# A change to a kernel

A Trainium2 kernel in Tile. Each change is traced through the code before it is run; then its result is given, and at the end why.

## The inputs

From the reference program:

~~~python
D_MODEL = 1024
BATCH = 1
SEQ = 512
DEPTH = 2
A_HEADS = 8
A_HEAD_DIM = 64
A_V_DIM = 2 * A_HEAD_DIM
A_WIDTH = A_HEADS * A_V_DIM
B_HEADS = 8
B_QK_DIM = 64
B_V_DIM = 128
B_WIDTH = B_HEADS * B_V_DIM
CONV_WIDTH = 4
CHUNK = 64
Q_BLOCK = 128
ROPE_THETA = 10000.0
EPS = 1e-6
NEG_INIT = -1e30
SPLITS = (
    A_HEADS * 2 * A_HEAD_DIM,
    A_HEADS * 2 * A_HEAD_DIM,
    A_WIDTH,
    A_WIDTH,
    2 * B_HEADS * B_QK_DIM,
    B_WIDTH,
    B_HEADS,
    B_HEADS,
    B_WIDTH,
    B_WIDTH,
    D_MODEL,
    D_MODEL,
)
D_IN = sum(SPLITS)
kernel_name = 'hybrid_diffattn_mlstm_gated_block'
_drawn_inputs = setup_inputs
def setup_inputs(seed: int = 0) -> dict:
    key = jax.random.key(seed)
    ks = jax.random.split(key, 16)
    f32 = jnp.float32
    x = jax.random.normal(ks[0], (BATCH, SEQ, D_MODEL), f32)
    offsets = jax.random.randint(ks[1], (BATCH, 1), 0, 4096, dtype=jnp.int32)
    positions = (offsets + jnp.arange(SEQ, dtype=jnp.int32)[None, :]).astype(jnp.int32)
    norm_g = 1.0 + 0.02 * jax.random.normal(ks[2], (DEPTH, D_MODEL), f32)
    w_in = jax.random.normal(ks[3], (DEPTH, D_MODEL, D_IN), f32) * D_MODEL ** -0.5
    q_norm_g = 1.0 + 0.02 * jax.random.normal(ks[4], (DEPTH, A_HEAD_DIM), f32)
    k_norm_g = 1.0 + 0.02 * jax.random.normal(ks[5], (DEPTH, A_HEAD_DIM), f32)
    lambda_qk = 0.1 * jax.random.normal(ks[6], (DEPTH, 4, A_HEAD_DIM), f32)
    attn_norm_g = 1.0 + 0.02 * jax.random.normal(ks[7], (DEPTH, A_V_DIM), f32)
    w_out_a = jax.random.normal(ks[8], (DEPTH, A_WIDTH, D_MODEL), f32) * A_WIDTH ** -0.5
    conv_w = jax.random.normal(ks[9], (DEPTH, CONV_WIDTH, 2 * B_HEADS * B_QK_DIM), f32) * CONV_WIDTH ** -0.5
    conv_b = 0.02 * jax.random.normal(ks[10], (DEPTH, 2 * B_HEADS * B_QK_DIM), f32)
    igate_b = 0.1 * jax.random.normal(ks[11], (DEPTH, B_HEADS), f32)
    fgate_b = jnp.linspace(3.0, 6.0, B_HEADS, dtype=f32)[None, :] + 0.1 * jax.random.normal(ks[12], (DEPTH, B_HEADS), f32)
    mlstm_norm_g = 1.0 + 0.02 * jax.random.normal(ks[13], (DEPTH, B_V_DIM), f32)
    w_out_b = jax.random.normal(ks[14], (DEPTH, B_WIDTH, D_MODEL), f32) * B_WIDTH ** -0.5
    w_o = jax.random.normal(ks[15], (DEPTH, D_MODEL, D_MODEL), f32) * D_MODEL ** -0.5
    return {'x': x, 'positions': positions, 'norm_g': norm_g, 'w_in': w_in, 'q_norm_g': q_norm_g,
            'k_norm_g': k_norm_g, 'lambda_qk': lambda_qk, 'attn_norm_g': attn_norm_g, 'w_out_a': w_out_a,
            'conv_w': conv_w, 'conv_b': conv_b, 'igate_b': igate_b, 'fgate_b': fgate_b,
            'mlstm_norm_g': mlstm_norm_g, 'w_out_b': w_out_b, 'w_o': w_o}
def setup_inputs(seed=0):
    import zlib
    import numpy as np
    out = dict(_drawn_inputs(seed))
    spreads = {}
    factors = {'norm_g': 3.05,
     'q_norm_g': 8.0,
     'k_norm_g': 7.38,
     'attn_norm_g': 8.0,
     'conv_b': 7.973,
     'igate_b': 64.0,
     'mlstm_norm_g': 8.0}
    for name, (base, spread) in spreads.items():
        noise = np.random.default_rng([zlib.crc32(name.encode()), seed]).standard_normal(out[name].shape)
        drawn = base * np.exp(spread * noise) if base else spread * noise
        out[name] = __import__('jax').numpy.asarray(drawn.astype(out[name].dtype))
    for name, factor in factors.items():
        out[name] = (out[name] * factor).astype(out[name].dtype)
    return out
~~~

## The kernel

This version passes the check below. Parts that the changes do not touch are left out, as marked.

~~~python
import heapq
import math
from contextlib import ExitStack
import concourse.bass as bass
import concourse.tile as tile
from concourse import mybir
from concourse._compat import with_exitstack
F32 = mybir.dt.float32
F32R = mybir.dt.float32r
I32 = mybir.dt.int32
AF = mybir.ActivationFunctionType
ALU = mybir.AluOpType
AX = mybir.AxisListType
PSUM = bass.MemoryType.PSUM
DRAM = bass.MemoryType.DRAM
P = 128
S = 512
D = 1024
NT = S // P
KT = D // P
EPS = 1e-6
NEG = -1e30
MAGIC = 12582912.0
C_ID, C_MA, C_MD, C_IF, C_SEL = 0, 128, 256, 384, 416
C_N = 424
G_AN, G_MN, G_CW, G_CB, G_FB, G_IB = 0, 1, 2, 34, 42, 43
G_N = 44
B_QK, B_LAM, B_N = 0, 128, 384
TUNE = {
# ... lines 30 to 40 left out
    "a0": 23,
    "ap": 18,
    "a4": 4,
    "ml": (1, 10, 11, 11, 13, 28),
    "ahead": 3,
# ... lines 46 to 52 left out
    "pwait": 0.2,
    "wdiff": 3673.3,
    "wsp": 3,
    "wa": (0, 0, 1, 0),
    "wb": (8, 56, 3, 1),
    "wahead": 4,
    "kact": (0, 2),
# ... lines 60 to 79 left out
def piece_keys():
    keys = []
    for c in range(4):
        keys += [("qk", c, kk) for kk in range(4)]
    for n in ("av", "bv", "wo"):
        for c in range(2):
            keys += [(n, c, kk) for kk in range(4)]
    for n in ("az", "bqk", "bo", "bz", "ga", "gb", "woa", "wob"):
        keys += [(n, m) for m in range(8)]
    return keys
KEYS = piece_keys()
KIDX = {k: i for i, k in enumerate(KEYS)}
class Recorder:
    ACT_SET = {"Exp": (0, 6), "Tanh": (0,), "Ln": (6,), "Sin": (9,)}
    SET_NAME = {0: "exp_and_others", 6: "natural_log_exp_and_others", 9: "trig_and_small"}
    def __init__(self, tc):
        self.tc, self.nc = tc, tc.nc
        self.ops = []
        self.acc = {}
        self.tiles = {}
        self.rings = {}
        self.bank = {}
        self.regions = {}
        self.pe_time = 0.0
    class Engine:
        def __init__(self, rec, name, eng):
            self._r, self._n, self._e = rec, name, eng
        def __getattr__(self, fn):
            def call(*a, **k):
                self._r.add(self._n, self._e, fn, a, k)
            return call
    def engine(self, name, eng):
        return Recorder.Engine(self, name, eng)
    def tile(self, pool, bufs, shape, dt, tag, name):
        t = pool.tile(shape, dt, tag=tag, name=name)
        self.own(t, (id(pool), tag), bufs)
        return t
    def own(self, t, ring, bufs):
        r = self.rings.setdefault(ring, {"all": [], "bufs": bufs})
        r["all"].append(t.tensor.name)
        self.tiles[t.tensor.name] = {"ring": ring, "ops": []}
    def region(self, ap):
        t = ap.tensor
        pat = tuple((st, n) for st, n in ap.ap)
        k = (tuple(t.shape), ap.offset, pat)
        if k not in self.regions:
            free = math.prod(k[0][1:])
            p0, np_ = ap.offset // free, pat[0][1]
            off = [ap.offset % free]
            for st, n in pat[1:]:
                if st in (1, -1) and n > 32:
                    off = [o + st * i for o in off for i in list(range(0, n, 32)) + [n - 1]]
                elif st:
                    off = [o + st * i for o in off for i in range(n)]
            mask = quad = 0
            for o in off:
                mask |= 1 << (o >> 5)
            for q in range(p0 // 32, (p0 + np_ - 1) // 32 + 1):
                quad |= 1 << q
            self.regions[k] = quad, mask
        return (t.name,) + self.regions[k]
    def add(self, eng, e, fn, a, k):
        i = len(self.ops)
# ... lines 143 to 183 left out
        rows = None
# ... lines 185 to 188 left out
    def cost(eng, fn, a, k):
        def cols(ap):
            n = 1
            for x in list(ap.shape)[1:]:
                n *= x
            return n
        def ps(ap):
            return isinstance(ap, bass.AP) and ap.space == PSUM
        n = cols(a[0])
# ... lines 198 to 229 left out
    def rate(o):
        src = o["a"][1]
        if o["k"].get("accum_op") is not None:
            return 150.0
        return 175.0 if src.space != DRAM or src.tensor.name.startswith("rows") else 360.0
    LAT = {("ACT", "DVE"): 131, ("ACT", "PE"): 262, ("ACT", "ACT"): 153, ("DVE", "ACT"): 130, ("DVE", "PE"): 240, ("DVE", "DVE"): 127,
           ("PE", "ACT"): 197, ("PE", "DVE"): 196, ("PE", "PE"): 0}
    def schedule(self):
# ... lines 238 to 277 left out
        free = dict.fromkeys(engs, 0.0)
        rt = [0.0] * n
        end = [0.0] * n
        dma = 0.0
# ... lines 282 to 284 left out
        def admit(i):
            for t in ops[i]["tiles"]:
                if not t["live"]:
                    r = rings[t["ring"]]
                    if not r["free"] or r["next"][-1] != t["name"]:
                        return None
            s = rt[i]
            for t in ops[i]["tiles"]:
                if not t["live"]:
                    s = max(s, min(rings[t["ring"]]["free"])[0])
            return s
        todo = [i for i in range(n) if not left[i]]
        cand = dict.fromkeys(engs)
        while len(order) < n:
# ... lines 299 to 340 left out
            if e in at_rows:
                if o["rows"] != at_rows[e]:
                    s = max(s, free[e] + 115.0)
                at_rows[e] = o["rows"]
            if e == "ACT":
                sets = self.ACT_SET.get(self.func(o))
                if sets and table not in sets:
                    s = max(s, free[e] + 1283.0)
                    table = sets[0]
                    load = table
            free[e] = s + c
            end[i] = s + c
            if o["fn"] == "dma_start":
                size = 4.0
                for x in list(o["a"][0].shape):
                    size *= x
                go = s + c if e == "POOL" else s
                dma = max(dma, go) + size / self.rate(o)
                end[i] = max(dma, go) + 2000.0
            for t in o["tiles"]:
                r = rings[t["ring"]]
                if not t["live"]:
                    t["live"] = True
                    cand = dict.fromkeys(engs)
                    m = min(r["free"])
                    r["free"].remove(m)
                    t["old"] = m[1]
                    r["next"].pop()
                    t["rel"] = 0.0
                t["left"] -= 1
                t["rel"] = max(t["rel"], end[i] + 200.0)
                if not t["left"]:
                    r["free"].append((t["rel"], t["name"]))
                    cand = dict.fromkeys(engs)
            o["load"] = load
# ... lines 376 to 382 left out
        self.end = end
        return [i for _, _, i in order]
    @staticmethod
    def func(o):
        f = [str(x) for x in o["a"] if "ActivationFunctionType" in str(type(x))]
        return f[0].split(".")[-1] if f else "Copy"
    def lat(self, a, b):
        return self.LAT.get((a["eng"], b["eng"]), 130 if a["eng"] != "POOL" else 400)
    def issue(self):
        order = self.schedule()
        self.nc.scalar.preload_act_table_set(self.SET_NAME[6])
        for i in order:
            o = self.ops[i]
            if o["load"] is not None:
                self.tc.keep_in_program_order(self.nc.scalar.preload_act_table_set(self.SET_NAME[o["load"]]))
            self.tc.keep_in_program_order(getattr(o["e"], o["fn"])(*o["a"], **o["k"]))
@with_exitstack
def kernel_body(ctx, tc, x, pos, wp, wg, cst, par, pb, ngb, out):
# ... lines 401 to 403 left out
    class Pool:
        def __init__(self, name, bufs, space=None):
            kw = {} if space is None else {"space": space}
            self.p, self.bufs, self.n = ctx.enter_context(tc.tile_pool(name=name, bufs=bufs, **kw)), bufs, name
        def tile(self, shape, dt, name, tag=None, bufs=None):
            kw = {} if bufs is None else {"bufs": bufs}
            t = self.p.tile(shape, dt, tag=tag or name, name=name, **kw)
            rec.own(t, (self.n, tag or name), bufs or self.bufs)
            return t
# ... lines 413 to 416 left out
    s5 = Pool("s5", 4)
# ... lines 418 to 422 left out
    ps_tr = Pool("ps_tr", 1, PSUM)
    ps_av = Pool("ps_av", 1, PSUM)
    dram = Pool("dram", 1, DRAM)
    V, A, T = rec.engine("DVE", nc.vector), rec.engine("ACT", nc.scalar), rec.engine("PE", nc.tensor)
    SY = rec.engine("SP", nc.sync)
    G = rec.engine("POOL", nc.gpsimd)
    def t2(name, dt=F32):
        return s2.tile([P, S], dt, tag="s2", name=name)
    def t5(shape, name, dt=F32):
        return s5.tile(shape, dt, tag="s5", name=name)
    def small(n, name, dt=F32):
        return sm.tile([P, n], dt, tag=f"sm{n}", name=name)
    def split(hi, lo, src):
        A.copy(hi, src)
        V.tensor_tensor(lo, src, hi.bitcast(F32), ALU.subtract)
    def mm3(dst, ah, al, bh, bl, first, last, **kw):
        T.matmul(dst, ah, bh, start=first, stop=False, **kw)
        T.matmul(dst, ah, bl, start=False, stop=False, **kw)
        T.matmul(dst, al, bh, start=False, stop=last, **kw)
    xcur = big.tile([P, NT, D], F32, tag="big", name="x0")
    xv = x.rearrange("(t p) d -> p t d", p=P)
    ct = cp.tile([P, C_N], F32, name="ct")
    posi = cp.tile([P, NT], I32, name="posi")
    ng0 = qkp.tile([P, D], F32, tag="q2", name="ng0")
    pt = [cp.tile([P, G_N], F32, name=f"par{l}") for l in range(depth)]
    def late_loads():
        SY.dma_start(posi, pos)
        for l in range(depth):
            SY.dma_start(pt[l], par[l])
    ident = ct[:, C_ID : C_ID + P]
    mask_a = ct[:, C_MA : C_MA + P]
    mask_d = ct[:, C_MD : C_MD + P]
    ones = cp.tile([P, P], F32R, name="ones")
    V.memset(ones.bitcast(F32), 1.0)
    epsc = cp.tile([P, 1], F32, name="epsc")
    V.memset(epsc, EPS)
    eps64 = cp.tile([P, 1], F32, name="eps64")
    V.memset(eps64, 64 * EPS)
    lneps = cp.tile([P, 1], F32, name="lneps")
    V.memset(lneps, math.log(EPS))
    zeroc = cp.tile([P, 1], F32, name="zeroc")
    V.memset(zeroc, 0.0)
    rows = dram.tile([16, S], F32, name="rows")
    if TUNE["warm"]:
        pw = ps_acc.tile([P, S], F32, tag="acc", name="warm")
# ... lines 468 to 471 left out
    cosv = cp.tile([P, NT, 32], F32, name="cosv")
    sinv = cp.tile([P, NT, 32], F32, name="sinv")
    def rope_tables():
        NF = NT * 32
        def flat(t):
            return t.rearrange("p a b -> p (a b)")
# ... lines 478 to 480 left out
        for tt in range(NT):
# ... lines 482 to 492 left out
        for _ in range(3):
# ... lines 494 to 510 left out
    def at(t, fn):
        state["n"] += 1
        heapq.heappush(due, (t, state["n"], fn))
    def defer(dt, fn):
        at(state["t"] + dt, fn)
    def run_due():
        fn = heapq.heappop(due)[2]
        if fn() is False:
            at(state["t"] + 1, fn)
    def until(done):
        n = 0
        while not done():
            run_due()
            n += 1
            assert n < 20000
    def room(n):
        return state["q2"] + n <= TUNE["slots"]
    def take(n, keep=lambda: 0):
        until(lambda: room(n + keep()))
        state["q2"] += n
    def give(n):
        state["q2"] -= n
    def q2(name):
        return qkp.tile([P, 2, S], F32R, tag="q2", name=name)
    def q2w(name, dt=F32R):
        return qkp.tile([P, D], dt, tag="q2", name=name)
    def half_zero(name, r):
        t = q2(name)
        G.memset(t[64 * (1 - r) : 64 * (2 - r)].bitcast(F32), 0.0)
        return t
    x1d = dram.tile([S, D], F32, name="x1d")
    def layer_events(l):
        lam_init = 0.8 - 0.6 * math.exp(-0.3 * l)
        par_l = pt[l]
        st = {}
        xres = x if l == 0 else x1d
        last_layer = l == depth - 1
        def layer_consts():
            pbt = t2(f"pb{l}")[:, :B_N]
            SY.dma_start(pbt, pb[l])
            ctab = cp.tile([P, NT, 2, 64], F32, tag="ctab", name=f"ctab{l}")
            stab = cp.tile([P, NT, 2, 64], F32, tag="stab", name=f"stab{l}")
            for i in range(2):
                g = pbt[:, B_QK + 64 * i : B_QK + 64 * i + 64]
                f8 = 8.0 if i else 1.0
                for hf in range(2):
                    gh = g[:, 32 * hf : 32 * hf + 32]
                    go = g[:, 32 * (1 - hf) : 32 * (1 - hf) + 32]
                    V.scalar_tensor_tensor(ctab[:, :, i, 32 * hf : 32 * hf + 32], cosv, f8, gh.unsqueeze(1).to_broadcast([P, NT, 32]), ALU.mult, ALU.mult)
                    V.scalar_tensor_tensor(
                        stab[:, :, i, 32 * hf : 32 * hf + 32], sinv, -f8 if hf == 0 else f8, go.unsqueeze(1).to_broadcast([P, NT, 32]), ALU.mult, ALU.mult
                    )
            st["ctab"], st["stab"] = ctab, stab
            lq = t2(f"lq{l}")[:, :128]
            lamv = pbt[:, B_LAM : B_LAM + 256].rearrange("p (a b d) -> p a b d", a=2, b=2)
            V.tensor_tensor(lq.rearrange("p (a d) -> p a d", a=2), lamv[:, :, 0, :], lamv[:, :, 1, :], ALU.mult)
            ld = small(2, f"ld{l}")
            V.tensor_reduce(ld, lq.rearrange("p (a d) -> p a d", a=2), AX.X, ALU.add)
            A.activation(ld, ld, AF.Exp)
            ml = cp.tile([P, 2], F32, tag=f"ml{l}", name=f"ml{l}")
            V.memset(ml[:, 0:1], 1.0)
# ... lines 572 to 574 left out
            gc = cp.tile([P, 2], F32, tag=f"gc{l}", name=f"gc{l}")
# ... lines 576 to 578 left out
        def norm_in():
            st["hh"] = big.tile([P, KT, S], F32R, tag="hh", name=f"hh{l}")
            st["hl"] = big.tile([P, KT, S], F32R, tag="hl", name=f"hl{l}")
            st["ss"] = cp.tile([P, NT], F32, tag=f"ss{l}", name=f"ss{l}")
            if l == 0:
                st["ng"] = ng0
            else:
                take(1)
                st["ng"] = q2w(f"ng{l}", F32)
                SY.dma_start(st["ng"], ngb[l])
        def norm_stat(tt):
            st[("junk", tt)] = t5([P, D], f"junk{l}_{tt}")
            A.activation(st[("junk", tt)], state["x"][tt], AF.Square, accum_out=st["ss"][:, tt : tt + 1])
        def norm_scale(tt):
            rs = st["ss"][:, tt : tt + 1]
            A.activation(rs, rs, AF.Ln, scale=1.0 / D, bias=epsc)
            A.activation(rs, rs, AF.Exp, scale=-0.5)
            for hf in range(2):
                cs = slice(hf * S, (hf + 1) * S)
                V.scalar_tensor_tensor(st[("junk", tt)][:, cs], state["x"][tt][:, cs], rs, st["ng"][:, cs], ALU.mult, ALU.mult)
            if l:
                give(1)
        def norm_back(tt):
# ... lines 602 to 604 left out
            for hf in range(2):
                pst = (ps_tr if hf == 0 else ps_av).tile([P, 4, P], F32, tag="tr" if hf == 0 else "av", name=f"ht{l}_{tt}_{hf}")
# ... lines 607 to 614 left out
        def tok_piece(key, lhs, done):
            n, c, kk = key
            def run(wh, wl):
                if kk == 0:
                    st[("acc", n, c)] = [ps_acc.tile([P, S], F32, tag="acc", name=f"{n}{l}_{c}_{t}") for t in range(NT)]
# ... lines 620 to 630 left out
        def feat_piece(key, rhs, done):
            n, m = key
            def run(wh, wl):
                acc = ps_acc.tile([P, S], F32, tag="acc", name=f"{n}{l}_{m}")
                wh3 = wh.rearrange("p (k n) -> p k n", k=KT)
                wl3 = wl.rearrange("p (k n) -> p k n", k=KT)
                for k in range(KT):
                    bh, bl = rhs(k)
                    mm3(acc, wh3[:, k, :], wl3[:, k, :], bh, bl, k == 0, k == KT - 1)
                    if k % 2 and k < KT - 1:
                        yield
                done(m, acc)
                yield
            return ("P", key, run)
        def h_tok(k, tt):
            return st["hh"][:, k, tt * P : (tt + 1) * P], st["hl"][:, k, tt * P : (tt + 1) * P]
        def h_all(k):
            return st["hh"][:, k, :], st["hl"][:, k, :]
        def o_all(k):
            until(lambda: st.get("heads") == 8)
            return st["o", k][:, 0, :], st["o", k][:, 1, :]
        CHAIN = {"P1": "X", "P6": "X", "P7": "X", "P4": "X", "P5": "Y", "P3": "Y", "P2": "Z"}
        LEFT = {"P1": "A00", "P2": "A01", "P3": "S4", "P4": "A11", "P5": "S1", "P6": "S2", "P7": "S3"}
        def seven(name, lhs, out, over):
            loc = {}
            seq = TUNE["prods"].split()
            def post(prod, t):
                X, Y, Z = (loc.get(c) for c in "XYZ")
                if prod == "P1":
                    if t == 0:
                        take(1)
                        loc["s1"] = q2w(f"s1_{name}{l}", F32)
                    A.copy(loc["s1"][:, S * t : S * t + S], X[t])
                elif prod == "P5":
# ... lines 665 to 680 left out
            def piece(prod, a):
                def run(wh, wl):
                    c = CHAIN[prod]
                    first = prod in ("P1", "P5", "P2")
                    if first and a == 0:
                        loc[c] = [ps_acc.tile([P, S], F32, tag="acc", name=f"{name}{l}_{prod}_{t}") for t in range(2)]
# ... lines 687 to 699 left out
        def u_half(op, k, t):
            ts = slice(t * P, t * P + P)
            if op == "A00":
                return tuple(x[:, st["ui"][k], ts] for x in st["uA"])
            w, o = {"A01": ("uB", 0), "A11": ("uB", 256), "S4": ("uY", 0), "S1": ("uY", 256), "S3": ("uZ", 0), "S2": ("uZ", 256)}[op]
            i = st["ui"][k]
            return tuple(x[:, i % 2, o + t * P : o + t * P + P] for x in st[w, i // 2])
        def u_over(prod):
            give({"P1": 2, "P3": 4, "P7": 4, "P4": 4}.get(prod, 0))
        def qk_done(c, tt, acc):
            if tt == 0:
                names = ("qs0", "qs1", "ks0", "ks1")
                if c % 2 == 0:
                    until(lambda: c == 0 or st.get(("A", 1), 0) > 5)
                    xt = big.tile([P, 8, S], F32R, tag="big", name=f"qk{l}_{c}x")
# ... lines 715 to 720 left out
                st[("rq", c)] = cp.tile([P, NT, 8], F32, tag=f"rq{c % 2}", name=f"rq{l}_{c}")
# ... lines 722 to 725 left out
            if tt in TUNE["qsq"]:
                for i in range(8):
                    A.activation(sq[:, 64 * i : 64 * i + 64], acc[:, 64 * i : 64 * i + 64], AF.Square, accum_out=ss[:, i : i + 1])
            else:
                A.activation(sq, acc, AF.Square)
                V.tensor_reduce(ss, sq.rearrange("p (g d) -> p g d", d=64), AX.X, ALU.add)
            rq = t2(f"rot{l}_{c}_{tt}")
            r2 = sq
            a4 = acc.rearrange("p (i g d) -> p i g d", i=2, g=4)
            q4 = rq.rearrange("p (i g d) -> p i g d", i=2, g=4)
            s4 = r2.rearrange("p (i g d) -> p i g d", i=2, g=4)
            ctab, stab = st["ctab"], st["stab"]
            V.tensor_tensor(q4, a4, ctab[:, tt].unsqueeze(2).to_broadcast([P, 2, 4, 64]), ALU.mult)
            for hf in range(2):
                o = 32 * hf
                V.tensor_tensor(
                    s4[:, :, :, o : o + 32],
                    a4[:, :, :, 32 - o : 64 - o],
                    stab[:, tt, :, o : o + 32].unsqueeze(2).to_broadcast([P, 2, 4, 32]),
                    ALU.mult,
                )
            V.tensor_tensor(rq, rq, r2, ALU.add)
            st[("rot", tt % 2)] = rq
            if tt % 2 == 0:
                return
            both = st["qss"]
            rqv = st[("rq", c)][:, tt - 1 : tt + 1, :].rearrange("p a b -> p (a b)")
            y = small(16, f"qy{l}_{c}_{tt}")
            A.activation(y, both, AF.Ln, bias=eps64)
            A.activation(y, y, AF.Exp, scale=-0.5)
            t = small(16, f"qt{l}_{c}_{tt}")
            V.tensor_tensor(t, y, y, ALU.mult)
# ... lines 758 to 760 left out
            for t in (tt - 1, tt):
                qk_back(c, t, st[("rot", t % 2)])
        def qk_back(c, tt, rq):
            k3 = rq[:, 256:512].rearrange("p (g d) -> p g d", d=64)
            rk = st[("rq", c)][:, tt, 4:8].unsqueeze(2).to_broadcast([P, 4, 64])
            if tt in TUNE["kact"]:
                for g in range(4):
                    A.activation(k3[:, g, :], k3[:, g, :], AF.Copy, scale=st[("rq", c)][:, tt, 4 + g : 5 + g])
            else:
                V.tensor_tensor(k3, k3, rk, ALU.mult)
            def back():
                pst = ps_tr.tile([P, 4, P], F32, tag="tr", name=f"qkt{l}_{c}_{tt}")
                for g in range(4):
                    T.transpose(pst[:, g, :], rq[:, g * P : (g + 1) * P], ident)
                ts = slice(tt * P, (tt + 1) * P)
                q0, q1, k0, k1 = (t[:, :, ts] for t in st[("qs", c)])
                kl0, kl1 = (t[:, :, ts] for t in st[("kl", c)])
                L, H = slice(0, 64), slice(64, 128)
                for q, k, kl, a, b in ((q0, k0, kl0, L, H), (q1, k1, kl1, H, L)):
                    A.copy(q[a], pst[a, 0:2, :])
                    V.tensor_tensor(q[b], pst[a, 0:2, :], q[a].bitcast(F32), ALU.subtract)
                    A.copy(k[a], pst[a, 2:4, :])
                    A.copy(k[b], pst[a, 2:4, :])
                    V.tensor_tensor(kl[a], pst[a, 2:4, :], k[a].bitcast(F32), ALU.subtract)
                st[("qkn", c)] = tt + 1
            defer(TUNE["qkt"], back)
        def v_done(tag):
            def f(c, tt, acc):
                take(1)
                v = q2(f"{tag}{l}_{c}_{tt}")
                st[(tag, c, tt)] = v
                split(v[:, 0, :], v[:, 1, :], acc)
            return f
        def silu2(dst, acc, name):
            t = t2(name)
            A.activation(t, acc, AF.Tanh, scale=0.5)
            V.scalar_tensor_tensor(dst, t, 1.0, acc, ALU.add, ALU.mult)
        def az_done(m, acc):
            if m > 1:
                until(lambda: st.get(("A", m - 2), 0) > 9)
            g = gp.tile([P, S], F32, tag="gate", name=f"saz{l}_{m}")
            silu2(g, acc, f"taz{l}_{m}")
            st[("az", m)] = g
        def bo_done(m, acc):
            until(lambda: st.get(("A", 6 + m), 0) > 9 if m < 2 else st.get(("M", m - 2), 0) > 5)
            g = gp.tile([P, S], F32, tag="gate", name=f"sbo{l}_{m}")
            A.activation(g, acc, AF.Tanh, scale=0.5)
            st[("bg", m)] = g
        def bz_done(m, acc):
            z = t2(f"sbz{l}_{m}")
            silu2(z, acc, f"tbz{l}_{m}")
            g = st[("bg", m)]
            V.scalar_tensor_tensor(g, g, 1.0, z, ALU.add, ALU.mult)
            st[("bgd", m)] = True
        def ga_done(m, acc):
            if "ua" not in st:
                until(lambda: st.get(("A", 5), 0) > 5)
                st["ua"] = big.tile([P, 8, S], F32, tag="big", name=f"ua{l}")
            A.activation(st["ua"][:, m, :], acc, AF.Tanh, scale=0.5)
            st[("ua", m)] = st["ua"][:, m, :]
        def woa_done(m, acc):
            st["nwoa"] = st.get("nwoa", 0) + 1
            if st["nwoa"] == 8:
                give(8)
            ua = st[("ua", m)]
            V.scalar_tensor_tensor(ua, ua, 1.0, acc, ALU.add, ALU.mult)
        def gb_done(m, acc):
            if m < 2:
                until(lambda: st.get(("M", 6 + m), 0) > 5)
            g = gp.tile([P, S], F32, tag="gate", name=f"sgb{l}_{m}")
            A.activation(g, acc, AF.Tanh, scale=0.5)
            st[("gb", m)] = g
        def wob_done(m, acc):
            n = st["nu"] = st.get("nu", -1) + 1
            g, u = st[("gb", m)], st["ua"][:, m, :]
            V.scalar_tensor_tensor(g, g, 1.0, acc, ALU.add, ALU.mult)
            V.tensor_tensor(u, g, u, ALU.add)
            st["ud", m] = True
            if st.get(("ud", (m + 4) % 8)):
                st.setdefault("up", []).append(m % 4)
            if n == 7:
                give(8)
            while len(st.get("up", [])) > len(st.get("ui", {})) and (n == 7 or len(st.get("ui", {})) < 2):
                u_forms(st["up"][len(st.setdefault("ui", {}))])
        def u_forms(k):
# ... lines 846 to 854 left out
            L, H = slice(0, 256), slice(256, S)
# ... lines 856 to 887 left out
        def bqk_done(m, acc):
# ... lines 889 to 898 left out
            L, H = slice(0, 64), slice(64, 128)
            n = 2 * grp + pl
            def keep():
                return 0 if st.get("nwoa", 0) else 8 - st.get("heads", 0)
# ... lines 903 to 918 left out
        def gate_piece():
            def run(wh, wl):
                acc = ps_acc.tile([P, S], F32, tag="acc", name=f"gt{l}")
                w3 = wh.rearrange("p (k n) -> p k n", k=KT)
                for k in range(KT):
                    bh, bl = h_all(k)
                    T.matmul(acc, w3[:, k, :], bh, start=k == 0, stop=False)
                    T.matmul(acc, w3[:, k, :], bl, start=False, stop=k == KT - 1)
                    if k % 2 and k < KT - 1:
                        yield
                gates(acc)
                yield
            return ("P", "gate", run)
        def gates(acc):
            R = slice(0, 8)
# ... lines 934 to 939 left out
            def logsig():
                pst = ps_tr.tile([P, NT * 8], F32, tag="tr", name=f"gft{l}")
# ... lines 942 to 958 left out
                def rest():
                    lf = ps_tr.tile([P, S], F32, tag="tr", name=f"glf{l}")[R]
# ... lines 961 to 974 left out
                    def back():
                        pst = ps_tr.tile([P, NT, 8], F32, tag="tr", name=f"gct{l}")
                        for i in range(NT):
                            T.transpose(pst[:, i, :], iv[:, i * P : (i + 1) * P], ident[0:8, 0:8])
                        gcol = cp.tile([P, NT, 8], F32, tag="gcol", name=f"gcol{l}")
                        A.copy(gcol, pst)
                        st["gcol"] = gcol
# ... lines 982 to 986 left out
            def step(i):
                def f():
                    prev = st.get((name[0], name[1] - 1), len(fns))
                    if pos[0] != i or not need(i) or (i == 0 and name[1] and prev < TUNE["gate" + name[0]]):
                        return False
                    fns[i]()
                    pos[0] = i + 1
                    st[name] = i + 1
                return f
            for i, dt in enumerate(offs):
                at(t0 + dt, step(i))
        OFF = (0, 512, 1024, 896)
        def attn_head(h, t0):
            c, hl, g = h // 2, h % 2, h // 4
            loc = {}
            def qk(j):
                n = P * (j + 1)
                sc = ps_sc.tile([P, 2, S], F32, tag="sc", name=f"sc{l}_{h}_{j}")
                qs = slice(j * P, (j + 1) * P)
                q, k, kl = st[("qs", c)][0:2], st[("qs", c)][2:4], st[("kl", c)]
                for r in range(2):
                    T.matmul(sc[:, r, :n], q[r][:, hl, qs], k[r][:, hl, :n], start=True, stop=False)
                    T.matmul(sc[:, r, :n], q[r][:, hl, qs], kl[r][:, hl, :n], start=False, stop=True)
                if j == 3 and hl:
                    give(2 if c % 2 == 0 else 6)
                dg = sc[:, :, n - P : n]
                V.tensor_tensor(dg, dg, mask_a.unsqueeze(1).to_broadcast([P, 2, P]), ALU.add)
                mx = small(2, f"mx{l}_{h}_{j}")
                V.tensor_reduce(mx, sc[:, :, :n], AX.X, ALU.max)
                rq = st[("rq", c)][:, j, 2 * hl : 2 * hl + 2]
                V.scalar_tensor_tensor(mx, mx, -1.0, rq, ALU.mult, ALU.mult)
                p = t5([P, 2, S], f"p{l}_{h}_{j}")
                sums = small(2, f"sums{l}_{h}_{j}")
                for r in range(2):
                    A.activation(p[:, r, :n], sc[:, r, :n], AF.Exp, bias=mx[:, r : r + 1], scale=rq[:, r : r + 1], accum_out=sums[:, r : r + 1])
                V.reciprocal(sums, sums)
                V.tensor_tensor(sums, sums, st["ml"], ALU.mult)
                if j in TUNE["actp"]:
                    A.activation(p[:, 1, :n], p[:, 1, :n], AF.Copy, scale=sums[:, 1:2])
                else:
                    V.tensor_scalar(p[:, 1, :n], p[:, 1, :n], sums[:, 1:2], None, ALU.mult)
                V.scalar_tensor_tensor(p[:, 0, :n], p[:, 0, :n], sums[:, 0:1], p[:, 1, :n], ALU.mult, ALU.add)
                loc["p", j] = p
            def tr(j):
                if j == 0:
                    loc["uh"] = t5([P, 1280], f"uh{l}_{h}", F32R)
                    loc["ul"] = t5([P, 1280], f"ul{l}_{h}", F32R)
                pst = ps_tr.tile([P, 4, P], F32, tag="tr", name=f"ut{l}_{h}_{j}")
                for k in range(j + 1):
                    T.transpose(pst[:, k, :], loc["p", j][:, 0, k * P : (k + 1) * P], ident)
                uh, ul = (loc[n].rearrange("p (b c) -> p b c", c=P) for n in ("uh", "ul"))
                bs = slice(j, j + 3 * min(j, 2) + 1, 3)
                split(uh[:, bs, :], ul[:, bs, :], pst[:, : min(j, 2) + 1, :])
                if j == 3:
                    split(uh[:, 7, :], ul[:, 7, :], pst[:, 3, :])
            def av():
                loc["av"] = o = ps_av.tile([P, S], F32, tag="av", name=f"av{l}_{h}")
# ... lines 1044 to 1055 left out
            def fin():
                take(1)
                st["o", h] = q2(f"oa{l}_{h}")
                o = loc["av"]
                r = ms_back(loc["ms"], f"a{l}_{h}", None)
                V.scalar_tensor_tensor(r, o, st["gc"][:, 0:1], r, ALU.mult, ALU.mult)
                V.tensor_tensor(r, r, st[("az", h)], ALU.mult)
                split(st["o", h][:, 0, :], st["o", h][:, 1, :], r)
                st["heads"] = h + 1
            def msq():
                loc["ms"] = ms_front(loc["av"], f"a{l}_{h}", h in TUNE["foldA"])
# ... lines 1067 to 1069 left out
            def need(i):
                if i in (0, 1, 3, 5) and st.get(("qkn", c), 0) < (1, 2, 0, 3, 0, 4)[i]:
                    return False
                if i == 8 and (("av", g, 3) not in st or st.get(("A", h - 1), 10) < 10):
                    return False
                return not (i == 9 and (("az", h) not in st or not room(1)))
            chain(("A", h), t0, o, fns, need)
        def fold(a, name):
            L, H = slice(0, 64), slice(64, 128)
            b = t2(f"fb_{name}")[L]
            yield b
            hl = t2(f"fo_{name}", F32R)
            V.tensor_tensor(a[L], a[L], b, ALU.add)
            A.copy(hl[L], a[L])
            V.tensor_tensor(hl[H], a[L], hl[L].bitcast(F32), ALU.subtract)
            yield [hl]
        def hi_lo(a, name):
            sh, sl = t2(f"msh_{name}", F32R), t2(f"msl_{name}", F32R)
            split(sh, sl, a)
            return [sh, sl]
        def psum_over(dst, parts):
            for i, t in enumerate(parts):
                T.matmul(dst, ones, t, start=i == 0, stop=i == len(parts) - 1)
        def ms_front(o, name, folded):
            sq = t2(f"ms_{name}")
            if not folded:
                A.activation(sq, o, AF.Square)
                return sq, hi_lo(sq, name)
            f = fold(sq, name)
            A.activation(sq[0:64], o[0:64], AF.Square)
            A.activation(next(f), o[64:128], AF.Square)
            return sq, next(f)
        def ms_back(parts, name, add):
            sq, parts = parts
            ms = ps_tr.tile([P, S], F32, tag="tr", name=f"msp_{name}")
            psum_over(ms, parts)
            if add is None:
                A.activation(sq, ms, AF.Ln, scale=1.0 / P, bias=epsc)
            else:
                V.scalar_tensor_tensor(sq, ms, 1.0 / P, add, ALU.mult, ALU.add)
                A.activation(sq, sq, AF.Ln)
            A.activation(sq, sq, AF.Exp, scale=-0.5)
            return sq
        def ml_head(h, t0):
            grp, pl = h // 4, (h % 4) // 2
            loc = {}
            def decay():
                dd = t5([P, 1280], f"dd{l}_{h}")
                for i in range(NT):
                    n = S - P * i
                    SY.dma_start(dd[:, OFF[i] : OFF[i] + n], rows[h : h + 1, P * i :].to_broadcast([P, n]))
                for o in (0, 896):
                    n = 1024 if o == 0 else 256
                    dg = dd[:, o : o + n].rearrange("p (a b) -> p a b", a=2)[:, :, 0:P]
                    V.tensor_tensor(dg, dg, mask_d.unsqueeze(1).to_broadcast([P, 2, P]), ALU.add)
                for i in range(NT):
                    seg = dd[:, OFF[i] : OFF[i] + S - P * i]
                    A.activation(seg, seg, AF.Exp, bias=st["gcol"][:, i, h : h + 1])
                loc["dd"] = dd
            def expm():
                em = t2(f"em{l}_{h}")
                SY.dma_start(em, rows[8 + h : 9 + h, :].to_broadcast([P, S]))
                loc["em"] = em
            def sT(dst, i):
                q, k, ql = st[("mq", h // 2)], st[("mk", h // 2)], st[("mql", grp)]
                ks = slice(P * i, P * (i + 1))
                T.matmul(dst, k[:, h % 2, ks], q[:, h % 2, P * i :], start=True, stop=False)
                T.matmul(dst, k[:, h % 2, ks], ql[h % 2][:, pl, P * i :], start=False, stop=True)
            def scores():
                dd = loc["dd"]
                sc = ps_sc.tile([P, 2, S], F32, tag="sc", name=f"ms{l}_{h}")
                sT(sc[:, 0, :], 0)
                sT(sc[:, 1, 0:384], 1)
                sT(sc[:, 1, 384:512], 3)
                V.scalar_tensor_tensor(dd[:, 0:1024], sc.rearrange("p a b -> p (a b)"), 2.0**-5, dd[:, 0:1024], ALU.mult, ALU.mult)
            def scores2():
                dd = loc["dd"]
                sc = ps_sc.tile([P, 2, S], F32, tag="sc", name=f"ms2{l}_{h}")
# ... lines 1148 to 1157 left out
            def num():
                o = ps_av.tile([P, S], F32, tag="av", name=f"num{l}_{h}")
                loc["num"] = o
                den = ps_tr.tile([P, S], F32, tag="tr", name=f"den{l}_{h}")
# ... lines 1162 to 1188 left out
            def fin():
                take(1)
                st["o", h] = q2(f"ob{l}_{h}")
                o = loc["num"]
                assert ("bgd", h) in st
                r = ms_back(loc["ms"], f"b{l}_{h}", loc["dq"])
                V.scalar_tensor_tensor(r, o, st["gc"][:, 1:2], r, ALU.mult, ALU.mult)
                V.tensor_tensor(r, r, st[("bg", h)], ALU.mult)
                split(st["o", h][:, 0, :], st["o", h][:, 1, :], r)
                st["heads"] = h + 1
            def need(i):
                if i == 0 and "gcol" not in st:
                    return False
                if i == 2 and (("mq", h // 2) not in st or ("mk", h // 2) not in st):
                    return False
                if i == 4 and (("bv", grp, 3) not in st or st.get(("M", h - 1), 6) < 6 or st[("A", 7)] < 10):
                    return False
                if i == 5 and st.get("nwoa", 0) < 8:
                    return False
                return not (i == 5 and (("bgd", h) not in st or not room(1)))
            chain(("M", h), t0, TUNE["ml"], [decay, expm, scores, scores2, num, fin], need)
        def tok(n, c, lhs, done):
            return [tok_piece((n, c, kk), lhs, done) for kk in range(4)]
        def fp(n, m, rhs, done):
            return feat_piece((n, m), rhs, done)
        ps = {}
        for c in range(4):
            ps["qk%d" % c] = tok("qk", c, h_tok, qk_done)
        for c in range(2):
            ps["av%d" % c] = tok("av", c, h_tok, v_done("av"))
            ps["bv%d" % c] = tok("bv", c, h_tok, v_done("bv"))
        ps["wo"] = seven("wo", u_half, wo_out, u_over)
        for n, rhs, done in (("az", h_all, az_done), ("ga", h_all, ga_done), ("gb", h_all, gb_done), ("bo", h_all, bo_done), ("bz", h_all, bz_done),
                             ("bqk", h_all, bqk_done), ("woa", o_all, woa_done), ("wob", o_all, wob_done)):
            for m in range(8):
                ps["%s%d" % (n, m)] = [fp(n, m, rhs, done)]
        ps["gate"] = [gate_piece()]
        out_p = []
        for n in TUNE["order"].split():
            out_p += ps.pop(n)
        assert not ps, ps.keys()
        def norm(tt):
            if tt == 0:
                norm_in()
            norm_stat(tt)
            norm_scale(tt)
            norm_back(tt)
        def begin(t0):
            if l == 0:
                for tt in range(NT):
                    norm(tt)
            if l == 0:
                at(t0 + TUNE["lc"], lambda: (rope_tables(), layer_consts()))
            else:
                at(t0 + TUNE["lc"], layer_consts)
            for h in range(8):
                attn_head(h, t0 + TUNE["a0"] + TUNE["ap"] * h + (TUNE["a4"] if h > 3 else 0))
            for h in range(8):
                ml_head(h, t0 + TUNE["m0"] + TUNE["mp"] * h + (TUNE["m4"] if h > 3 else 0))
# ... lines 1248 to 1257 left out
    def source(l, n, kh, c, a):
        return wp[l, KIDX[n, c, 2 * kh + a]]
# ... lines 1260 to 1274 left out
    def way(i):
        key = pieces[i][1]
        if key == "gate" or key[0] == "seven" and key[2] not in ("P1", "P2", "P3"):
            return "s"
        for w in "ab":
            lo, hi, step, ph = TUNE["w" + w]
            if lo <= i % per < hi and i % step in ((ph,) if isinstance(ph, int) else ph):
                return w
        return "s"
    def wtile(name, dt):
        tag = name.rstrip("0123456789")
        return wpool.tile([P, 1024], dt, tag=tag, bufs=2 if tag == "wr" else 3, name=name)
    def src_of(i):
        l, key = pieces[i]
        if key == "gate":
            return wg[l]
        if key[0] == "seven":
            _, n, prod, a = key
            return source(l, n, *{"P1": (0, 0), "P2": (1, 0), "P3": (1, 1)}[prod], a)
        return wp[l, KIDX[key]]
# ... lines 1295 to 1314 left out
    def load_sums(i):
        if i < len(pieces) and pieces[i][1][0] == "seven" and pieces[i][1][2] in ("P5", "P7") and ("sum", i) not in loaded:
            l, (_, n, prod, a) = pieces[i]
            add_up(l, n, {"P5": "T1", "P7": "T3"}[prod], a)
            loaded["sum", i] = True
# ... lines 1320 to 1374 left out
        for _ in run(*ready[i]):
# ... lines 1376 to 1436 left out
_ORDER = ["x", "pos", "wp", "wg", "cst", "par", "pb", "ngb"]
def kernel(**inputs):
# ... lines 1439 to 1444 left out
    for name in _ORDER:
        a = laid[name]
        arrays[f"in_{name}_dram"] = a
        args.append(nc.dram_tensor(f"in_{name}_dram", a.shape, mybir.dt.from_np(a.dtype), kind="ExternalInput").ap())
    args.append(nc.dram_tensor("out_0_dram", (S, D), F32, kind="ExternalOutput").ap())
# ... lines 1450 to 1454 left out
~~~

## The check

Each version is built for the chip and then run in the instruction-level simulator with its race detector on. The run must end, and the outputs must be finite and agree with the reference within bounds. A version can fail by a data race, a semaphore race, a deadlock, NaN or inf, wrong values, a read of memory that it has not written, or a refusal by the build. The simulator fills memory that was never written with NaN and refuses most reads of bytes that still belong to an earlier tile. Tile gives a tile its slot at its first write; tiles of one tag take their slots in the order in which the code first writes them, while other ready work may be reordered; a deadlock over slots is found when the kernel is built.

## Change 1, to the kernel above

~~~diff
--- before.py
+++ after.py
@@ -53,6 +53,7 @@
     "pwait": 0.2,
     "wdiff": 3673.3,
     "wsp": 3,
+    "qq": 2,
     "wa": (0, 0, 1, 0),
     "wb": (8, 56, 3, 1),
     "wahead": 4,
@@ -124,6 +125,16 @@
         k = (tuple(t.shape), ap.offset, pat)
         if k not in self.regions:
             free = math.prod(k[0][1:])
+            if t.name.startswith("scr"):
+                off = [ap.offset]
+                for st, n in pat:
+                    off = [o + st * i for o in off for i in (range(n) if st > 1 else range(0, n, 32))]
+                quad = mask = 0
+                for o in off:
+                    quad |= 1 << o // free // 256
+                    mask |= 1 << o % free // 32
+                self.regions[k] = quad, mask
+                return (t.name,) + self.regions[k]
             p0, np_ = ap.offset // free, pat[0][1]
             off = [ap.offset % free]
             for st, n in pat[1:]:
@@ -356,7 +367,7 @@
                     size *= x
                 go = s + c if e == "POOL" else s
                 dma = max(dma, go) + size / self.rate(o)
-                end[i] = max(dma, go) + 2000.0
+                end[i] = max(dma, go) + (4000.0 if o["a"][1].tensor.name.startswith("rows") else 2500.0)
             for t in o["tiles"]:
                 r = rings[t["ring"]]
                 if not t["live"]:
@@ -439,6 +450,7 @@
         T.matmul(dst, ah, bh, start=first, stop=False, **kw)
         T.matmul(dst, ah, bl, start=False, stop=False, **kw)
         T.matmul(dst, al, bh, start=False, stop=last, **kw)
+    QW, QR = (SY, SY) if TUNE["qq"] == 0 else (G, SY) if TUNE["qq"] == 1 else (G, G)
     xcur = big.tile([P, NT, D], F32, tag="big", name="x0")
     xv = x.rearrange("(t p) d -> p t d", p=P)
     ct = cp.tile([P, C_N], F32, name="ct")
@@ -446,7 +458,8 @@
     ng0 = qkp.tile([P, D], F32, tag="q2", name="ng0")
     pt = [cp.tile([P, G_N], F32, name=f"par{l}") for l in range(depth)]
     def late_loads():
-        SY.dma_start(posi, pos)
+        for c in range(NT):
+            SY.dma_start(posi[32 * c : 32 * c + 32, :], pos.rearrange("(d t) c -> c d t", t=NT)[c])
         for l in range(depth):
             SY.dma_start(pt[l], par[l])
     ident = ct[:, C_ID : C_ID + P]
@@ -552,7 +565,7 @@
             stab = cp.tile([P, NT, 2, 64], F32, tag="stab", name=f"stab{l}")
             for i in range(2):
                 g = pbt[:, B_QK + 64 * i : B_QK + 64 * i + 64]
-                f8 = 8.0 if i else 1.0
+                f8 = 8.0 if i else -1.0
                 for hf in range(2):
                     gh = g[:, 32 * hf : 32 * hf + 32]
                     go = g[:, 32 * (1 - hf) : 32 * (1 - hf) + 32]
@@ -644,6 +657,8 @@
             return ("P", key, run)
         def h_tok(k, tt):
             return st["hh"][:, k, tt * P : (tt + 1) * P], st["hl"][:, k, tt * P : (tt + 1) * P]
+        def h_perm(k, tt):
+            return st["hh"][:, k, tt::NT], st["hl"][:, k, tt::NT]
         def h_all(k):
             return st["hh"][:, k, :], st["hl"][:, k, :]
         def o_all(k):
@@ -736,14 +751,9 @@
             s4 = r2.rearrange("p (i g d) -> p i g d", i=2, g=4)
             ctab, stab = st["ctab"], st["stab"]
             V.tensor_tensor(q4, a4, ctab[:, tt].unsqueeze(2).to_broadcast([P, 2, 4, 64]), ALU.mult)
-            for hf in range(2):
-                o = 32 * hf
-                V.tensor_tensor(
-                    s4[:, :, :, o : o + 32],
-                    a4[:, :, :, 32 - o : 64 - o],
-                    stab[:, tt, :, o : o + 32].unsqueeze(2).to_broadcast([P, 2, 4, 32]),
-                    ALU.mult,
-                )
+            a5, s5_ = (x.rearrange("p (i g h d) -> p i g h d", i=2, g=4, h=2) for x in (acc, r2))
+            stb = stab[:, tt].rearrange("p i (h d) -> p i h d", h=2).unsqueeze(2).to_broadcast([P, 2, 4, 2, 32])
+            V.tensor_tensor(s5_, a5[:, :, :, ::-1, :], stb, ALU.mult)
             V.tensor_tensor(rq, rq, r2, ALU.add)
             st[("rot", tt % 2)] = rq
             if tt % 2 == 0:
@@ -761,28 +771,43 @@
             for t in (tt - 1, tt):
                 qk_back(c, t, st[("rot", t % 2)])
         def qk_back(c, tt, rq):
-            k3 = rq[:, 256:512].rearrange("p (g d) -> p g d", d=64)
-            rk = st[("rq", c)][:, tt, 4:8].unsqueeze(2).to_broadcast([P, 4, 64])
+            r8 = rq.rearrange("p (g d) -> p g d", d=64)
             if tt in TUNE["kact"]:
-                for g in range(4):
-                    A.activation(k3[:, g, :], k3[:, g, :], AF.Copy, scale=st[("rq", c)][:, tt, 4 + g : 5 + g])
+                for g in range(8):
+                    A.activation(r8[:, g, :], r8[:, g, :], AF.Copy, scale=st[("rq", c)][:, tt, g : g + 1])
             else:
-                V.tensor_tensor(k3, k3, rk, ALU.mult)
+                V.tensor_tensor(r8, r8, st[("rq", c)][:, tt, 0:8].unsqueeze(2).to_broadcast([P, 8, 64]), ALU.mult)
+            if tt == 0:
+                take(2)
+                st["tr"] = [q2w(f"tr{i}{l}_{c}", F32) for i in range(2)]
+            for i in range(2):
+                V.transpose(st["tr"][i].rearrange("p (a r) -> p a r", r=P)[:, :, tt::NT], rq[:, 256 * i : 256 * i + 256])
+            if tt < NT - 1:
+                return
+            scr = dram.tile([S, S], F32, name=f"scr{l}_{c}")
+            for i in range(2):
+                for b in range(NT):
+                    QW.dma_start(
+                        scr[256 * i : 256 * i + 256, P * b : P * b + P].rearrange("(a b) r -> b a r", b=32),
+                        st["tr"][i][32 * b : 32 * b + 32].rearrange("p (a r) -> p a r", r=P),
+                    )
+            give(2)
             def back():
-                pst = ps_tr.tile([P, 4, P], F32, tag="tr", name=f"qkt{l}_{c}_{tt}")
-                for g in range(4):
-                    T.transpose(pst[:, g, :], rq[:, g * P : (g + 1) * P], ident)
-                ts = slice(tt * P, (tt + 1) * P)
-                q0, q1, k0, k1 = (t[:, :, ts] for t in st[("qs", c)])
-                kl0, kl1 = (t[:, :, ts] for t in st[("kl", c)])
                 L, H = slice(0, 64), slice(64, 128)
-                for q, k, kl, a, b in ((q0, k0, kl0, L, H), (q1, k1, kl1, H, L)):
-                    A.copy(q[a], pst[a, 0:2, :])
-                    V.tensor_tensor(q[b], pst[a, 0:2, :], q[a].bitcast(F32), ALU.subtract)
-                    A.copy(k[a], pst[a, 2:4, :])
-                    A.copy(k[b], pst[a, 2:4, :])
-                    V.tensor_tensor(kl[a], pst[a, 2:4, :], k[a].bitcast(F32), ALU.subtract)
-                st[("qkn", c)] = tt + 1
+                s5 = scr.rearrange("(i g e f) t -> i e f g t", i=2, g=2, e=2)
+                (q0, q1, k0, k1), (kl0, kl1) = st[("qs", c)], st[("kl", c)]
+                take(2)
+                for e, q, k, kl, a, b in ((0, q0, k0, kl0, L, H), (1, q1, k1, kl1, H, L)):
+                    r = q2w(f"re{e}{l}_{c}", F32).rearrange("p (g t) -> p g t", g=2)
+                    QR.dma_start(r[a], s5[0, e])
+                    G.dma_start(q[a], s5[0, e])
+                    QR.dma_start(r[b], s5[1, e])
+                    G.dma_start(k[a], s5[1, e])
+                    G.dma_start(k[b], s5[1, e])
+                    V.tensor_tensor(q[b], r[a], q[a].bitcast(F32), ALU.subtract)
+                    V.tensor_tensor(kl[a], r[b], k[b].bitcast(F32), ALU.subtract)
+                give(2)
+                st[("qkn", c)] = NT
             defer(TUNE["qkt"], back)
         def v_done(tag):
             def f(c, tt, acc):
@@ -1010,15 +1035,13 @@
                 if j == 3 and hl:
                     give(2 if c % 2 == 0 else 6)
                 dg = sc[:, :, n - P : n]
-                V.tensor_tensor(dg, dg, mask_a.unsqueeze(1).to_broadcast([P, 2, P]), ALU.add)
+                V.tensor_tensor(dg, dg, mask_a.unsqueeze(1).to_broadcast([P, 2, P]), ALU.subtract)
                 mx = small(2, f"mx{l}_{h}_{j}")
-                V.tensor_reduce(mx, sc[:, :, :n], AX.X, ALU.max)
-                rq = st[("rq", c)][:, j, 2 * hl : 2 * hl + 2]
-                V.scalar_tensor_tensor(mx, mx, -1.0, rq, ALU.mult, ALU.mult)
+                V.tensor_reduce(mx, sc[:, :, :n], AX.X, ALU.min)
                 p = t5([P, 2, S], f"p{l}_{h}_{j}")
                 sums = small(2, f"sums{l}_{h}_{j}")
                 for r in range(2):
-                    A.activation(p[:, r, :n], sc[:, r, :n], AF.Exp, bias=mx[:, r : r + 1], scale=rq[:, r : r + 1], accum_out=sums[:, r : r + 1])
+                    A.activation(p[:, r, :n], sc[:, r, :n], AF.Exp, bias=mx[:, r : r + 1], scale=-1.0, accum_out=sums[:, r : r + 1])
                 V.reciprocal(sums, sums)
                 V.tensor_tensor(sums, sums, st["ml"], ALU.mult)
                 if j in TUNE["actp"]:
@@ -1117,7 +1140,7 @@
                 dd = t5([P, 1280], f"dd{l}_{h}")
                 for i in range(NT):
                     n = S - P * i
-                    SY.dma_start(dd[:, OFF[i] : OFF[i] + n], rows[h : h + 1, P * i :].to_broadcast([P, n]))
+                    G.dma_start(dd[:, OFF[i] : OFF[i] + n], rows[h : h + 1, P * i :].to_broadcast([P, n]))
                 for o in (0, 896):
                     n = 1024 if o == 0 else 256
                     dg = dd[:, o : o + n].rearrange("p (a b) -> p a b", a=2)[:, :, 0:P]
@@ -1128,7 +1151,7 @@
                 loc["dd"] = dd
             def expm():
                 em = t2(f"em{l}_{h}")
-                SY.dma_start(em, rows[8 + h : 9 + h, :].to_broadcast([P, S]))
+                G.dma_start(em, rows[8 + h : 9 + h, :].to_broadcast([P, S]))
                 loc["em"] = em
             def sT(dst, i):
                 q, k, ql = st[("mq", h // 2)], st[("mk", h // 2)], st[("mql", grp)]
@@ -1213,7 +1236,7 @@
             return feat_piece((n, m), rhs, done)
         ps = {}
         for c in range(4):
-            ps["qk%d" % c] = tok("qk", c, h_tok, qk_done)
+            ps["qk%d" % c] = tok("qk", c, h_perm, qk_done)
         for c in range(2):
             ps["av%d" % c] = tok("av", c, h_tok, v_done("av"))
             ps["bv%d" % c] = tok("bv", c, h_tok, v_done("bv"))
~~~

### Trace

1. The hunks in order.
- `TUNE["qq"] = 2` is new.
- `region` gets a branch for tensors named `scr*`.
- The recorder's DMA end estimate changes from 2000 to 4000 or 2500.
- `QW, QR` become `(G, G)`.
- `posi` is loaded by four DMAs through a rearranged `pos`.
- `f8` becomes -1.0 for i=0 (q).
- `h_perm` is new: columns `tt::NT` of `hh`/`hl`.
- Two rotary multiplies become one, with a reversed dim.
- `qk_back` scales all 8 groups, transposes on VectorE into two `q2` tiles, writes DRAM `scr`, and reloads from it into `q`, `k` and two `q2` tiles.
- `attn_head` negates: subtracted mask, `ALU.min`, `scale=-1.0`.
- `decay` and `expm` loads move from SY to G.
- The qk pieces use `h_perm`.

2. Do token and position agree? `h_perm` puts token 4p+tt on partition p. The DMA gives `posi[32c+d, t] = pos[4d+t, c]`. If `pos` is host-laid as [p,t] = token 128t+p, as the old load with contiguous token tiles required, that is token 128c+4d+t = 4(32c+d)+t. For c=0,d=0,t=1 it is token 1; c=1,d=0,t=0 is token 128 on partition 32; c=3,d=31,t=3 is 511 on partition 127. The four DMAs write all 128 partitions of `posi`. The source's last step is 4 elements, so there is one descriptor per element, 128 per DMA: slow but legal by the Trainium skill's DMA page. Both sides are int32, so SY does no cast. `cosv` and `sinv` then index [p, tt] in the permuted order, which `ctab[:, tt]` uses.

3. Do the rotary signs survive? For q, `f8=-1` negates `ctab` by multiplication, and `stab` uses `-f8` and `f8`, so both terms flip and q becomes -q. The k factor is still 8. The merged multiply: output half h takes input half 1-h through `::-1`, as `32 - o : 64 - o` did for o=0 and 32.

4. Does that operand fit the engine? The skill gives `tensor_tensor` three 3-D patterns. `acc` has i step 256 and g step 64 with count 4, which fold to [64,8], then [-32,2], [1,32]: three. `stb` is [64,2], [0,4], and h,d fold to [1,64]: three. The output folds to one run. Each fits when folded separately; whether the builder folds is not printed. One input is in PSUM, one in SBUF, which is allowed. This remains a moderate build risk.

5. The transpose. The Trainium skill's VectorE page says it works in 32×32 blocks. Input `rq[:, 256i : 256i+256]` has 8 blocks per quadrant. The output is [128,8,32] with step 4, 256 elements on each side, so the counts match. Block a, quadrant b: out[32b+j, a, 4r+tt] = rq[32b+r, 32a+j], whose token is 4(32b+r)+tt = 128b+(4r+tt). After tt=0..3 every r' in 0..127 of each a is written, so the 1024 columns of both tiles are full before the DMA, which runs only at `tt == NT - 1`. Input and output are SBUF F32.

6. The scr write: `(a b) r -> b a r` with b=32 sends partition 32b+j, block a to row 256i+32a+j, columns 128b.. . Shapes are [32,8,128] on both sides; 2×4 writes cover 512×512. SBUF partitions come from dim 0 only. Reads: `s5[0, e]` has row 128g+64e+f, shape [64,2,512], equal to `q[a]`. The old `pst[a, 0:2, :]` held exactly feature 128g+64e+f. `s5[1, e]` adds 256 for k. They match.

7. Is the read ordered after the write? Two DMAs on one queue are not ordered, the skill says. `scr` is a tile of the DRAM pool, so Tile tracks RAW and inserts semaphores. The recorder must also not reorder them: its new `region` gives `quad` = bit of row//256 and `mask` = column//32. A write with i=0, b=1 has quad 1 and mask bits 4..7; a read of i=0 has quad 1 and bits 0..15; they intersect. `1 << o // free // 256` parses as a shift by the quotient. The cache key lacks the name, but no printed tile else is [512,512]. Conflict with a write is thus visible.

8. Hi/lo. `G.dma_start(q[a], ...)` takes F32 to F32R, a cast; the skill confines casts to GpSimd, and `G` issues it. Then `q[b] = r[a] - q[a]`: both SBUF inputs start at the same partition (0 or 64), hence no differing-quadrant hazard. `kl[a] = r[b] - k[b]` likewise. Both halves of `k` hold hi, the first half of `q` hi and the other lo; `kl[b]` needs zero. `half_zero` exists for that; its call is left out. The same q, k, kl layout feeds the two matmuls.

9. Does the softmax agree? Scores are now -s, already scaled by `rq` for q and for k, so no `rq` remains. `dg - mask_a` adds +1e30 where masked if the mask is -1e30. `min` gives -max s; exp(-sc + min) = exp(s - max). Masked entries give exp of about -1e30, zero. Diagonals keep each row nonempty. Queries and keys in `q`, `k` are back in natural order, so block j and `v` via `h_tok` agree.

10. Slots. `take(2)` at tt=0 precedes the two `tr` tiles; `give(2)` follows the writes, and Tile's release still waits for the DMA reads. `back` takes two more for `re0`, `re1`, each filled on both halves before being read. Could odd c deadlock? There the qs tiles appear to be `q2` tiles (`else 6`) first written in `back`, while `tr` is first written earlier. Tile orders by first write, so `tr` goes first. The recorder's `r["next"]` is built in left-out lines; if it followed creation order, `tr` would wait for qs and qs for `scr`. That is not visible, so no verdict rests on it.

11. Event loop: `st["tr"]` lacks c, but `qk_done` of one c ends before the next c writes it, and the DMAs are recorded before then. `back` binds its own `scr`. `qkn` is set to 4 at once, satisfying every `need` threshold. Local `s5` in `back` does not touch the pool used by `t5`.

12. `decay` and `expm` on G: same dtype, a broadcast source, legal on SWDGE. `rows` remains a tracked DRAM tile, and `dd` and `em` are read after a Tile wait. Pool order among queues carries nothing else. Neighbouring `half_zero` memsets write tracked tiles, too.

13. Weighing: no printed line yields a certain fault. The open risks are pattern folding in step 4 and the ring order in step 10. The riskiest new access is the read of `scr` right after its scattered writes, closed by `scr = dram.tile(...)` with the covering `region`. The forecast is that the version most likely passes.

Verdict before the run: it passes the check (chance of passing: 73 in 100).

### Result

The version passed the check.

## Why change 1 passed

A near version produced NaN or inf:

~~~text
NonfiniteError: scr0_0_178 has 65536 nan elements, 100%
~~~

From that version to this one:

~~~diff
--- before.py
+++ after.py
@@ -126,4 +126,14 @@
         if k not in self.regions:
             free = math.prod(k[0][1:])
+            if t.name.startswith("scr"):
+                off = [ap.offset]
+                for st, n in pat:
+                    off = [o + st * i for o in off for i in (range(n) if st > 1 else range(0, n, 32))]
+                quad = mask = 0
+                for o in off:
+                    quad |= 1 << o // free // 256
+                    mask |= 1 << o % free // 32
+                self.regions[k] = quad, mask
+                return (t.name,) + self.regions[k]
             p0, np_ = ap.offset // free, pat[0][1]
             off = [ap.offset % free]
~~~

The easiest place to break was the DRAM round trip through `scr`: blockwise writes, then strided reads, replayed in an order that the `Recorder` chooses. The rule comes from the code and the message. The recorder must see each read of `scr` overlap the writes, or it may emit the read first.

The general `region` code takes rows from `p0` and `pat[0][1]` alone and folds later row steps into `mask`. For a write of half i, `p0` is 256i with 32 rows, so only quad bit 8i is set, although eight blocks of 32 rows are written. For the read `s5[i, 1]`, `p0` is 256i + 64 with 64 rows, giving bits 8i+2 and 8i+3. These do not meet, so that read looks independent of every write. For e = 0 the bits do meet.

The near version lacks only the `scr` branch. Its message reports 65536 NaN elements, 100%, in a tile named `scr0_0_178`. One read is 64 × 2 × 512 = 65536 elements, so likely an e = 1 read went ahead of the writes of its half; the message does not name the pair.

The branch, with `quad |= 1 << o // free // 256`, walks every row step and sets one bit per half. Each write and read of a half share it, and the columns meet in `mask`.

The trace in hindsight. Step 7 decided it: it worked the new `region` bits for a write and a read and found them intersecting. It did not compute the old bits, which miss the e = 1 reads.

Step 8 is false in "the first half of `q` hi and the other lo": that holds for e = 0 only. For e = 1, `a` is `H`, so partitions 64 to 127 hold hi and 0 to 63 lo.

Steps 2 (layout of `pos`), 8 (`half_zero` call) and 10 (the qs tiles, the ring order) rested on left-out lines. The result settles, for the build and simulator, the pattern folding in step 4 and the deadlock doubt in step 10. Behaviour on a chip is not run.

To carry over. When a kernel with its own reordering recorder gains a DRAM tile whose access patterns step rows in later dims, compute the recorder's overlap bits for each write and read, including the reads that start away from the write's first rows.
